# Placement of the Vector engine's iota table for the one-hot rows of peer_route

A Trainium2 kernel in raw Bass, reviewed for correctness before it was run.

## The reference

~~~python
import math, functools
import jax, jax.numpy as jnp
from jax import lax
import numpy as np
D_MODEL = 1024
BATCH = 1
SEQ = 1024
DEPTH = 1
DEC_BATCH = 8
DEC_SEQ = 4
PAST_LEN = 2048
PAGE_SIZE = 128
HEAD_DIM = 64
MIX_WIDTH = D_MODEL
DIFF_HEADS = MIX_WIDTH // (4 * HEAD_DIM)
DIFF_WIDTH = DIFF_HEADS * 2 * HEAD_DIM
DIL_WIDTH = MIX_WIDTH - DIFF_WIDTH
DIL_HEADS = DIL_WIDTH // HEAD_DIM
DIL_CONFIGS = ((128, 1), (512, 4), (2048, 16))
MAX_WINDOW = max(w for w, _ in DIL_CONFIGS)
PROJ_WIDTH = 3 * DIFF_WIDTH + 3 * DIL_WIDTH
ROPE_THETA = 10000.0
ATTN_SCALE = HEAD_DIM ** -0.5
Q_BLOCK = 128
N_KEYS = 128
N_EXPERTS = N_KEYS * N_KEYS
PEER_HEADS = 8
PEER_QDIM = 256
PEER_TOPK = 16
PEER_BLOCK = 128
NORM_EPS = 1e-6
SUBLN_EPS = 1e-5
NEG_INF = -1e30
kernel_name = "hymba_diffattn_dilated_peer_adaln_step"
def _rmsnorm(x, g, eps=NORM_EPS):
    xf = x.astype(jnp.float32)
    y = xf * lax.rsqrt(jnp.mean(xf * xf, axis=-1, keepdims=True) + eps) * g.astype(jnp.float32)
    return y.astype(x.dtype)
def _rope(x, pos):
    half = x.shape[-1] // 2
    inv = ROPE_THETA ** (-jnp.arange(half, dtype=jnp.float32) / half)
    ang = pos.astype(jnp.float32)[:, None] * inv[None, :]
    shape = (1, ang.shape[0]) + (1,) * (x.ndim - 3) + (half,)
    cos = jnp.cos(ang).reshape(shape)
    sin = jnp.sin(ang).reshape(shape)
    xf = x.astype(jnp.float32)
    x1, x2 = xf[..., :half], xf[..., half:]
    return jnp.concatenate([x1 * cos - x2 * sin, x2 * cos + x1 * sin], axis=-1).astype(x.dtype)
def _modulation(c, w, b):
    m = jax.nn.silu(c) @ w + b
    return [t[:, None, :] for t in jnp.split(m, 6, axis=-1)]
def _modulate(h, shift, scale):
    return h * (1.0 + scale) + shift
def _project(h, w_in, pos):
    B, S, _ = h.shape
    p = h @ w_in
    cuts = [DIFF_WIDTH, 2 * DIFF_WIDTH, 3 * DIFF_WIDTH, 3 * DIFF_WIDTH + DIL_WIDTH, 3 * DIFF_WIDTH + 2 * DIL_WIDTH]
    qa, ka, va, qb, kb, vb = jnp.split(p, cuts, axis=-1)
    qa = _rope(qa.reshape(B, S, DIFF_HEADS, 2, HEAD_DIM), pos)
    ka = _rope(ka.reshape(B, S, DIFF_HEADS, 2, HEAD_DIM), pos)
    va = va.reshape(B, S, DIFF_HEADS, 2 * HEAD_DIM)
    qb = _rope(qb.reshape(B, S, DIL_HEADS, HEAD_DIM), pos)
    kb = _rope(kb.reshape(B, S, DIL_HEADS, HEAD_DIM), pos)
    vb = vb.reshape(B, S, DIL_HEADS, HEAD_DIM)
    return qa, ka, va, qb, kb, vb
def _diff_lambda(lam, layer):
    lam_init = 0.8 - 0.6 * math.exp(-0.3 * layer)
    lf = lam.astype(jnp.float32)
    lam_full = jnp.exp(jnp.sum(lf[0] * lf[1])) - jnp.exp(jnp.sum(lf[2] * lf[3])) + lam_init
    return lam_full, lam_init
def _diff_combine(s, mask, v, lam):
    p = jax.nn.softmax(jnp.where(mask, s, NEG_INF), axis=-1)
    a = p[:, :, 0] - lam * p[:, :, 1]
    return jnp.einsum('bhqk,bkhe->bqhe', a, v.astype(jnp.float32))
def _diff_attn_prompt(q, k, v, lam):
    B, S, H, _, Dh = q.shape
    nb = S // Q_BLOCK
    qblocks = q.reshape(B, nb, Q_BLOCK, H, 2, Dh).swapaxes(0, 1)
    kpos = jnp.arange(S)
    def one(args):
        qblk, start = args
        s = jnp.einsum('bqhcd,bkhcd->bhcqk', qblk, k).astype(jnp.float32) * ATTN_SCALE
        qpos = start + jnp.arange(Q_BLOCK)
        return _diff_combine(s, kpos[None, :] <= qpos[:, None], v, lam)
    o = lax.map(one, (qblocks, jnp.arange(nb) * Q_BLOCK))
    return o.swapaxes(0, 1).reshape(B, S, H, 2 * Dh)
def _diff_attn_sample(q, k_new, v_new, k_pool, v_pool, page_table, lam):
    DB, DS, H, _, Dh = q.shape
    past = page_table.shape[1] * k_pool.shape[1]
    kp = k_pool[page_table].reshape(DB, past, H, 2, Dh)
    vp = v_pool[page_table].reshape(DB, past, H, 2 * Dh)
    k_all = jnp.concatenate([kp, k_new], axis=1)
    v_all = jnp.concatenate([vp, v_new], axis=1)
    s = jnp.einsum('bqhcd,bkhcd->bhcqk', q, k_all).astype(jnp.float32) * ATTN_SCALE
    mask = jnp.arange(past + DS)[None, :] <= past + jnp.arange(DS)[:, None]
    return _diff_combine(s, mask, v_all, lam)
def _dilated_prompt(q, k, v, window, dil):
    B, S, H, Dh = q.shape
    span = window // dil
    L = S // dil
    nb = -(-L // span)
    Lp = nb * span
    def split(a):
        return a.reshape(B, L, dil, H, Dh).transpose(0, 2, 1, 3, 4)
    qs = jnp.pad(split(q), ((0, 0), (0, 0), (0, Lp - L), (0, 0), (0, 0))).reshape(B, dil, nb, span, H, Dh)
    pad_k = ((0, 0), (0, 0), (span, Lp - L), (0, 0), (0, 0))
    kr = jnp.pad(split(k), pad_k).reshape(B, dil, nb + 1, span, H, Dh)
    vr = jnp.pad(split(v), pad_k).reshape(B, dil, nb + 1, span, H, Dh)
    kb = jnp.concatenate([kr[:, :, :-1], kr[:, :, 1:]], axis=3)
    vb = jnp.concatenate([vr[:, :, :-1], vr[:, :, 1:]], axis=3)
    s = jnp.einsum('brnqhd,brnkhd->brnqhk', qs, kb).astype(jnp.float32) * ATTN_SCALE
    qi = jnp.arange(span)[:, None]
    kk = jnp.arange(2 * span)[None, :]
    rel = kk - qi
    blk = jnp.arange(nb)[:, None, None]
    valid = (rel >= 0) & (rel <= span) & (blk * span + kk - span >= 0)
    s = jnp.where(valid[None, None, :, :, None, :], s, NEG_INF)
    m = jnp.max(s, axis=-1)
    p = jnp.exp(s - m[..., None])
    l = jnp.sum(p, axis=-1)
    o = jnp.einsum('brnqhk,brnkhd->brnqhd', p, vb.astype(jnp.float32)) / l[..., None]
    def merge(a):
        a = a.reshape((B, dil, Lp) + a.shape[4:])[:, :, :L]
        a = jnp.moveaxis(a, 1, 2)
        return a.reshape((B, S) + a.shape[3:])
    return merge(o), merge(m), merge(l)
def _dilated_sample(q, k_all, v_all, buf_len, window, dil):
    DS = q.shape[1]
    span = window // dil
    idx = buf_len + jnp.arange(DS)[:, None] - dil * jnp.arange(span + 1)[None, :]
    valid = idx >= 0
    idx = jnp.maximum(idx, 0)
    kg = k_all[:, idx]
    vg = v_all[:, idx]
    s = jnp.einsum('bqhd,bqjhd->bqhj', q, kg).astype(jnp.float32) * ATTN_SCALE
    s = jnp.where(valid[None, :, None, :], s, NEG_INF)
    m = jnp.max(s, axis=-1)
    p = jnp.exp(s - m[..., None])
    l = jnp.sum(p, axis=-1)
    o = jnp.einsum('bqhj,bqjhd->bqhd', p, vg.astype(jnp.float32)) / l[..., None]
    return o, m, l
def _combine_branches(branches):
    M = functools.reduce(jnp.maximum, [m for _, m, _ in branches])
    ws = [l * jnp.exp(m - M) for _, m, l in branches]
    den = functools.reduce(jnp.add, ws)
    num = functools.reduce(jnp.add, [w[..., None] * o for (o, _, _), w in zip(branches, ws)])
    return num / den[..., None]
def _mix_out(oa, ob, subln_g, lam_init, w_o, dtype):
    B, S = oa.shape[:2]
    oa = _rmsnorm(oa, subln_g, SUBLN_EPS) * (1.0 - lam_init)
    o = jnp.concatenate([oa.reshape(B, S, DIFF_WIDTH), ob.reshape(B, S, DIL_WIDTH)], axis=-1).astype(dtype)
    return o @ w_o
def _peer(h, wq, keys, u_tab, v_tab):
    B, S, D = h.shape
    t = h.reshape(B * S, D)
    T = t.shape[0]
    Tp = -(-T // PEER_BLOCK) * PEER_BLOCK
    t = jnp.pad(t, ((0, Tp - T), (0, 0)))
    def one(tb):
        q = (tb @ wq).reshape(PEER_BLOCK, PEER_HEADS, 2, PEER_QDIM // 2)
        s = jnp.einsum('thcd,hcnd->thcn', q, keys).astype(jnp.float32)
        sv, si = lax.top_k(s, PEER_TOPK)
        cand = sv[:, :, 0, :, None] + sv[:, :, 1, None, :]
        cv, ci = lax.top_k(cand.reshape(PEER_BLOCK, PEER_HEADS, PEER_TOPK * PEER_TOPK), PEER_TOPK)
        i1 = jnp.take_along_axis(si[:, :, 0], ci // PEER_TOPK, axis=-1)
        i2 = jnp.take_along_axis(si[:, :, 1], ci % PEER_TOPK, axis=-1)
        e = i1 * N_KEYS + i2
        g = jax.nn.softmax(cv, axis=-1)
        a = jax.nn.gelu(jnp.einsum('td,thkd->thk', tb, u_tab[e]).astype(jnp.float32), approximate=False)
        return jnp.einsum('thk,thkd->td', (g * a).astype(tb.dtype), v_tab[e])
    out = lax.map(one, t.reshape(Tp // PEER_BLOCK, PEER_BLOCK, D))
    return out.reshape(Tp, D)[:T].reshape(B, S, D)
def setup_inputs(seed: int = 0) -> dict:
    key = jax.random.key(seed)
    ks = jax.random.split(key, 24)
    f32 = jnp.float32
    n_pages = PAST_LEN // PAGE_SIZE
    n_used = DEC_BATCH * n_pages
    n_pool = n_used + max(1, n_used // 4)
    win_buf = min(MAX_WINDOW, PAST_LEN)
    def nrm(k, shape, s=1.0):
        return jax.random.normal(k, shape, f32) * s
    page_table = jax.random.permutation(ks[6], n_pool)[:n_used].reshape(DEC_BATCH, n_pages).astype(jnp.int32)
    return {
        "x_prompt": nrm(ks[0], (BATCH, SEQ, D_MODEL)),
        "x_sample": nrm(ks[1], (DEC_BATCH, DEC_SEQ, D_MODEL)),
        "cache_k_diff": nrm(ks[2], (DEPTH, n_pool, PAGE_SIZE, DIFF_HEADS, 2 * HEAD_DIM)),
        "cache_v_diff": nrm(ks[3], (DEPTH, n_pool, PAGE_SIZE, DIFF_HEADS, 2 * HEAD_DIM)),
        "state_k_win": nrm(ks[4], (DEPTH, DEC_BATCH, win_buf, DIL_HEADS, HEAD_DIM)),
        "state_v_win": nrm(ks[5], (DEPTH, DEC_BATCH, win_buf, DIL_HEADS, HEAD_DIM)),
        "page_table": page_table,
        "c_prompt": nrm(ks[7], (BATCH, D_MODEL)),
        "c_sample": nrm(ks[8], (DEC_BATCH, D_MODEL)),
        "ada_w": nrm(ks[9], (DEPTH, D_MODEL, 6 * D_MODEL), D_MODEL ** -0.5),
        "ada_b": nrm(ks[10], (DEPTH, 6 * D_MODEL), 0.01),
        "norm_attn_g": 1.0 + nrm(ks[11], (DEPTH, D_MODEL), 0.01),
        "norm_ffn_g": 1.0 + nrm(ks[12], (DEPTH, D_MODEL), 0.01),
        "w_in": nrm(ks[13], (DEPTH, D_MODEL, PROJ_WIDTH), D_MODEL ** -0.5),
        "w_o": nrm(ks[14], (DEPTH, MIX_WIDTH, D_MODEL), MIX_WIDTH ** -0.5),
        "diff_lambda": nrm(ks[15], (DEPTH, 4, HEAD_DIM), 0.1),
        "diff_subln_g": 1.0 + nrm(ks[16], (DEPTH, 2 * HEAD_DIM), 0.01),
        "peer_wq": nrm(ks[17], (DEPTH, D_MODEL, PEER_HEADS * PEER_QDIM), D_MODEL ** -0.5),
        "peer_keys": nrm(ks[18], (DEPTH, PEER_HEADS, 2, N_KEYS, PEER_QDIM // 2), (PEER_QDIM // 2) ** -0.5),
        "peer_u": nrm(ks[19], (DEPTH, N_EXPERTS, D_MODEL), D_MODEL ** -0.5),
        "peer_v": nrm(ks[20], (DEPTH, N_EXPERTS, D_MODEL), PEER_HEADS ** -0.5),
        "final_norm_g": 1.0 + nrm(ks[21], (D_MODEL,), 0.01),
    }
def reference(x_prompt, x_sample, cache_k_diff, cache_v_diff, state_k_win, state_v_win, page_table,
              c_prompt, c_sample, ada_w, ada_b, norm_attn_g, norm_ffn_g, w_in, w_o, diff_lambda,
              diff_subln_g, peer_wq, peer_keys, peer_u, peer_v, final_norm_g):
    B, S, _ = x_prompt.shape
    DB, DS, _ = x_sample.shape
    past = page_table.shape[1] * cache_k_diff.shape[2]
    buf_len = state_k_win.shape[2]
    pos_p = jnp.arange(S)
    pos_s = past + jnp.arange(DS)
    xp, xs = x_prompt, x_sample
    kdp, vdp, kwp, vwp, kds, vds, kws, vws = [], [], [], [], [], [], [], []
    for l in range(DEPTH):
        lam, lam_init = _diff_lambda(diff_lambda[l], l)
        mp = _modulation(c_prompt, ada_w[l], ada_b[l])
        ms = _modulation(c_sample, ada_w[l], ada_b[l])
        hp = _modulate(_rmsnorm(xp, norm_attn_g[l]), mp[0], mp[1])
        qa, ka, va, qb, kb, vb = _project(hp, w_in[l], pos_p)
        oa = _diff_attn_prompt(qa, ka, va, lam)
        ob = _combine_branches([_dilated_prompt(qb, kb, vb, w, d) for w, d in DIL_CONFIGS])
        xp = xp + mp[2] * _mix_out(oa, ob, diff_subln_g[l], lam_init, w_o[l], xp.dtype)
        wlen = min(MAX_WINDOW, S)
        kdp.append(ka.reshape(B, S, DIFF_HEADS, 2 * HEAD_DIM))
        vdp.append(va)
        kwp.append(kb[:, S - wlen:])
        vwp.append(vb[:, S - wlen:])
        hs = _modulate(_rmsnorm(xs, norm_attn_g[l]), ms[0], ms[1])
        qa, ka, va, qb, kb, vb = _project(hs, w_in[l], pos_s)
        oa = _diff_attn_sample(qa, ka, va, cache_k_diff[l], cache_v_diff[l], page_table, lam)
        k_all = jnp.concatenate([state_k_win[l], kb], axis=1)
        v_all = jnp.concatenate([state_v_win[l], vb], axis=1)
        ob = _combine_branches([_dilated_sample(qb, k_all, v_all, buf_len, w, d) for w, d in DIL_CONFIGS])
        xs = xs + ms[2] * _mix_out(oa, ob, diff_subln_g[l], lam_init, w_o[l], xs.dtype)
        keep = min(MAX_WINDOW, buf_len + DS)
        kds.append(ka.reshape(DB, DS, DIFF_HEADS, 2 * HEAD_DIM))
        vds.append(va)
        kws.append(k_all[:, buf_len + DS - keep:])
        vws.append(v_all[:, buf_len + DS - keep:])
        xp = xp + mp[5] * _peer(_modulate(_rmsnorm(xp, norm_ffn_g[l]), mp[3], mp[4]),
                                peer_wq[l], peer_keys[l], peer_u[l], peer_v[l])
        xs = xs + ms[5] * _peer(_modulate(_rmsnorm(xs, norm_ffn_g[l]), ms[3], ms[4]),
                                peer_wq[l], peer_keys[l], peer_u[l], peer_v[l])
    y_prompt = _rmsnorm(xp, final_norm_g)
    y_sample = _rmsnorm(xs, final_norm_g)
    return (y_prompt, y_sample, jnp.stack(kdp), jnp.stack(vdp), jnp.stack(kwp), jnp.stack(vwp),
            jnp.stack(kds), jnp.stack(vds), jnp.stack(kws), jnp.stack(vws))
_drawn_inputs = setup_inputs
def setup_inputs(seed=0):
    import zlib
    import numpy as np
    out = dict(_drawn_inputs(seed))
    spreads = {}
    factors = {'ada_b': 3.217,
     'norm_attn_g': 6.442,
     'norm_ffn_g': 23.991,
     'diff_subln_g': 38.915,
     'final_norm_g': 29.862}
    for name, (base, spread) in spreads.items():
        noise = np.random.default_rng([zlib.crc32(name.encode()), seed]).standard_normal(out[name].shape)
        drawn = base * np.exp(spread * noise) if base else spread * noise
        out[name] = __import__('jax').numpy.asarray(drawn.astype(out[name].dtype))
    for name, factor in factors.items():
        out[name] = (out[name] * factor).astype(out[name].dtype)
    return out
~~~

## The kernel before

This version passed the check below.

Parts that the change does not touch are left out, as marked.

~~~python
import math
from contextlib import ExitStack
import concourse.bass as bass
import numpy as np
from concourse import mybir
ACT = mybir.ActivationFunctionType
ALU = mybir.AluOpType
AX = mybir.AxisListType
F32 = mybir.dt.float32
F32R = mybir.dt.float32r
U32 = mybir.dt.uint32
I32 = mybir.dt.int32
ds = bass.ds
P = 128
D = 1024
KC = D // P
TP = 1024
NT = TP // P
NSEQ, SQ = 8, 4
TS = NSEQ * SQ
T = TP + TS
GROUP = 512
PROJ = 6 * GROUP
HD = 64
CH = GROUP // P
PAST = 2048
PAGES = PAST // P
NCOND = 1 + NSEQ
NMOD = 6 * KC
SCALE = HD ** -0.5
NEG = -1e30
LAM_INIT = 0.8 - 0.6 * math.exp(-0.3 * 0)
EPS, SUBLN_EPS = 1e-6, 1e-5
NK = 128
PH = 8
TOPK = 16
NHC = 2 * PH
SHIFT1, SCALE1, GATE1, SHIFT2, SCALE2, GATE2 = range(6)
ND = 5
DT = ND * P
NBD, WD = 2, DT // 2
GTK = T - DT
GP = NT - ND
STEPS = GP * P + TS
class Steps:
    def __init__(self, nc, name):
        self.sem, self.base, self.n, self.per = nc.alloc_semaphore(name), 0, 0, 0
# ... lines 48 to 61 left out
def host_tables():
    half = HD // 2
    inv = (np.float32(10000.0) ** (-np.arange(half, dtype=np.float32) / np.float32(half))).astype(np.float32)
    pos = np.concatenate([np.arange(TP), np.tile(PAST + np.arange(SQ), NSEQ)]).astype(np.float32)
# ... lines 66 to 82 left out
    return {
# ... lines 84 to 88 left out
        "t_gsel": np.tile(np.eye(TS, dtype=np.float32), (P // TS, 1)),
# ... lines 90 to 93 left out
def project(nc, io, keep):
    ORDER = (5, 4, 2, 1, 0, 3)
    ROPE = (4, 1, 0, 3)
    UNITS = 6 * (NT + 1)
    BANKS = 4
    RAW = 3
    HALF = KC // 2
    PHASES = 3
    BLOCKS = NMOD // PHASES
    CUT = 4 * P
    NSMALL = 12
    SIDE = 2
    ADA_AT = {1: 2, 2: 13}
    RING = 8
    with ExitStack() as ctx:
        def sb(name, shape, dt=F32):
            return ctx.enter_context(nc.sbuf_tensor(name, shape, dt))
# ... lines 111 to 134 left out
        pj = ctx.enter_context(nc.psum_tensor("p_pj", [P, BANKS, GROUP], F32))
        pT = ctx.enter_context(nc.psum_tensor("p_pT", [P, 512], F32))
        pM = ctx.enter_context(nc.psum_tensor("p_pM", [P, GROUP], F32))
        pX = ctx.enter_context(nc.psum_tensor("p_pX", [P, CH, P], F32))
        small_in = nc.alloc_semaphore("p_small_in")
        rope_in = nc.alloc_semaphore("p_rope_in")
        x_in = [nc.alloc_semaphore(f"p_x_in{k}") for k in range(KC)]
        raw_in = [nc.alloc_semaphore(f"p_raw_in{u}") for u in range(RAW)]
        silu_done = nc.alloc_semaphore("p_silu_done")
        ones_done = nc.alloc_semaphore("p_ones_done")
        turned = nc.alloc_semaphore("p_turned")
        turned_out = nc.alloc_semaphore("p_turned_out")
        lam_exp = nc.alloc_semaphore("p_lam_exp")
        lam_sum = nc.alloc_semaphore("p_lam_sum")
        lam_one = nc.alloc_semaphore("p_lam_one")
        lam_all = nc.alloc_semaphore("p_lam_all")
        ada_used = nc.alloc_semaphore("p_ada_used")
        row_out = nc.alloc_semaphore("p_row_out")
        row_turned = nc.alloc_semaphore("p_row_turned")
        mod_out = nc.alloc_semaphore("p_mod_out")
        squared = nc.alloc_semaphore("p_squared")
        summed = nc.alloc_semaphore("p_summed")
        mean_done = nc.alloc_semaphore("p_mean_done")
        root_done = nc.alloc_semaphore("p_root_done")
        whi_done = nc.alloc_semaphore("p_whi_done")
        wlo_done = nc.alloc_semaphore("p_wlo_done")
        h_done = nc.alloc_semaphore("p_h_done")
        hi_done = nc.alloc_semaphore("p_hi_done")
        lo_done = nc.alloc_semaphore("p_lo_done")
        late_done = nc.alloc_semaphore("p_late_done")
        late_hi = nc.alloc_semaphore("p_late_hi")
        late_lo = nc.alloc_semaphore("p_late_lo")
        proj_done = nc.alloc_semaphore("p_proj_done")
        side_read = nc.alloc_semaphore("p_side_read")
        side_out = nc.alloc_semaphore("p_side_out")
        rope_read = nc.alloc_semaphore("p_rope_read")
        rope_rows = nc.alloc_semaphore("p_rope_rows")
        v_rows = nc.alloc_semaphore("p_v_rows")
        stored = [nc.alloc_semaphore(f"p_stored{u}") for u in range(RING)]
        tail = nc.alloc_semaphore("p_tail")
# ... lines 175 to 198 left out
        with nc.Block() as block:
            @block.sync
            def _(sp):
# ... lines 202 to 250 left out
                sp.dma_start(keep.ident[:], io["t_ident"]).then_inc(small_in, 16)
                sp.dma_start(keep.iota[:], io["t_iota"]).then_inc(small_in, 16)
                sp.dma_start(keep.halves[:], io["t_halves"]).then_inc(small_in, 16)
                sp.dma_start(gsel[:], io["t_gsel"]).then_inc(small_in, 16)
# ... lines 255 to 348 left out
            def _(pe):
# ... lines 350 to 404 left out
                NR = NMOD + 3 * KC + 1
# ... lines 406 to 550 left out
WIN_SHARES = 28
WIN_SHARE = (PAST - SQ) // WIN_SHARES
# ... lines 553 to 563 left out
def prompt_attn(nc, io, keep):
    NB = NT
    CHUNKS = 2 * CH
    TILES = CHUNKS * NB
    LEAD = 3
    BANKS = 2
    with ExitStack() as ctx:
        def sb(name, shape, dt=F32):
            return ctx.enter_context(nc.sbuf_tensor(name, shape, dt))
# ... lines 573 to 576 left out
        S = sb("a_S", [P, LEAD, 2, TP])
        A = sb("a_A", [P, 2, 2, TP])
        AT = sb("a_AT", [P, 2, 2, NB, P])
# ... lines 580 to 583 left out
        pS = ctx.enter_context(nc.psum_tensor("a_pS", [P, 2, TP], F32))
        pT = ctx.enter_context(nc.psum_tensor("a_pT", [P, BANKS, 4, P], F32))
        pO = ctx.enter_context(nc.psum_tensor("a_pO", [P, 2, 512], F32))
        bias_in = nc.alloc_semaphore("a_bias_in")
        pages_in = nc.alloc_semaphore("a_pages_in")
        qk_in = [nc.alloc_semaphore(f"a_qk_in{u}") for u in range(2)]
        v_in = [nc.alloc_semaphore(f"a_v_in{u}") for u in range(2)]
        turned = nc.alloc_semaphore("a_turned")
        evicted = nc.alloc_semaphore("a_evicted")
        scored = nc.alloc_semaphore("a_scored")
        max_done = nc.alloc_semaphore("a_max_done")
        exp_done = nc.alloc_semaphore("a_exp_done")
        probs = nc.alloc_semaphore("a_probs")
        mixed = nc.alloc_semaphore("a_mixed")
        mixed_out = nc.alloc_semaphore("a_mixed_out")
        win_out = [nc.alloc_semaphore(f"a_win_out{u}") for u in range(2)]
# ... lines 600 to 786 left out
NBK = 3
W = T // NBK
WP = TP - 2 * W
def by_seq(ap):
    return ap.rearrange("p (b q) -> p b q", b=NSEQ)
def sample_attn(nc, io, keep):
    R = 2 * CH * SQ
    NB = P // R
    KEYS = PAST // NB
    PB = KEYS // P
    UNITS = 2 * NSEQ
    SW = KEYS + SQ
    with ExitStack() as ctx:
        def sb(name, shape, dt=F32):
            return ctx.enter_context(nc.sbuf_tensor(name, shape, dt))
# ... lines 802 to 808 left out
        S = sb("s_S", [P, SW])
        AT = sb("s_AT", [P, PB, P])
# ... lines 811 to 813 left out
        O = [room[:, u] for u in range(UNITS - 2)] + [keep.kv0[:, n, 0:GROUP] for n in range(2)]
# ... lines 815 to 819 left out
        J = keep.kv0[:, 4:6].rearrange("p a n -> p (a n)").rearrange("p (j n) -> p j n", j=4)
        wts = sb("s_wts", [P, NSEQ, 2])
        selw = keep.kv0[:, 2, 0:GROUP].rearrange("p (u r) -> p u r", u=UNITS)
        pJ = ctx.enter_context(nc.psum_tensor("s_pJ", [P, 4, 512], F32))
        pR = ctx.enter_context(nc.psum_tensor("s_pR", [P, 4, 512], F32))
# ... lines 825 to 828 left out
        NEW = KEYS
        TURNED = KEYS + SQ
        small_in = nc.alloc_semaphore("s_small_in")
        new_turned = nc.alloc_semaphore("s_new_turned")
        new_out = nc.alloc_semaphore("s_new_out")
        kv_in = [keep.kv0_in, nc.alloc_semaphore("s_kv1_in")]
        vnew_in = nc.alloc_semaphore("s_vnew_in")
        zeroed = nc.alloc_semaphore("s_zeroed")
        qd_done = nc.alloc_semaphore("s_qd_done")
        scored = nc.alloc_semaphore("s_scored")
        max_done = nc.alloc_semaphore("s_max_done")
        exp_done = nc.alloc_semaphore("s_exp_done")
        probs_turned = nc.alloc_semaphore("s_probs_turned")
        probs_out = nc.alloc_semaphore("s_probs_out")
        mixed = nc.alloc_semaphore("s_mixed")
        mixed_out = nc.alloc_semaphore("s_mixed_out")
        stats_turned = nc.alloc_semaphore("s_stats_turned")
        shifted = nc.alloc_semaphore("s_shifted")
        w_exp = nc.alloc_semaphore("s_w_exp")
        w_done = nc.alloc_semaphore("s_w_done")
        w_turned = nc.alloc_semaphore("s_w_turned")
        sel_done = nc.alloc_semaphore("s_sel_done")
        joined = nc.alloc_semaphore("s_joined")
        joined_out = nc.alloc_semaphore("s_joined_out")
        first_done = nc.alloc_semaphore("s_first_done")
        rows_turned = nc.alloc_semaphore("s_rows_turned")
        dve = Steps(nc, "s_dve")
        with nc.Block() as block:
# ... lines 857 to 879 left out
            def _(pe):
                pe.wait_ge(small_in, 48)
                for t in range(2):
                    for c in range(2 * CH):
                        g, n = c // CH, c % CH
                        col = (3 * g + t) * GROUP + n * P
                        tr = nc.tensor.transpose(pA[:, (t * 2 * CH + c) * TS:(t * 2 * CH + c + 1) * TS],
                                                 new[:, col:col + P], keep.ident[0:TS, 0:TS])
                tr.then_inc(new_turned, 1)
                pe.wait_ge(new_out, 1)
                pe.wait_ge(zeroed, 2)
                LOADS = (PAGES, NB)
# ... lines 892 to 942 left out
            def _(v):
# ... lines 944 to 955 left out
                def unit(b, g):
                    u = 2 * b + g
                    col = slice(u, u + 1)
                    v.wait_ge(scored, u + 1)
                    step(v, dve, nc.vector.tensor_tensor_reduce(S[:], pS[:, 0:SW], bias[:, g], SCALE, -3e38,
                                                                ALU.add, ALU.max, mx[:, col]))
                    nc.vector.tensor_scalar(nmx[:, col], mx[:, col], -1.0, None, ALU.mult).then_inc(max_done, 1)
                    if b + 1 < NSEQ:
                        queries(b + 1, g)
# ... lines 965 to 1004 left out
            def _(act):
                for u in range(UNITS):
                    col = slice(u, u + 1)
                    act.wait_ge(max_done, u + 1)
                    if u:
                        act.wait_ge(probs_turned, u)
                    nc.scalar.activation(S[:], S[:], ACT.Exp, bias=nmx[:, col], accum_out=sums[:, col]).then_inc(exp_done, 1)
                    act.wait_ge(probs_turned, u + 1)
                    nc.scalar.activation(AT[:], pT[:], ACT.Copy).then_inc(probs_out, 1)
# ... lines 1014 to 1018 left out
def mix_out(nc, io, keep):
    BLOCKS = (slice(DT, T), slice(0, WD), slice(WD, DT))
    NBL = len(BLOCKS)
    WIDE = GTK
    BANKS = 4
    OWN = GP * P
    UNITS = NBL * KC
    HEADS = list(range(CH, KC)) + list(range(CH))
    with ExitStack() as ctx:
        def sb(name, shape, dt=F32):
            return ctx.enter_context(nc.sbuf_tensor(name, shape, dt))
# ... lines 1030 to 1042 left out
        pj = ctx.enter_context(nc.psum_tensor("o_pj", [P, BANKS, 512], F32))
        pB = ctx.enter_context(nc.psum_tensor("o_pB", [P, BANKS, 512], F32))
        wo_in = [nc.alloc_semaphore(f"o_wo_in{u}") for u in range(2)]
        x_in = [nc.alloc_semaphore(f"o_x_in{n}") for n in range(KC)]
        head_squared = nc.alloc_semaphore("o_head_squared")
        head_summed = nc.alloc_semaphore("o_head_summed")
        head_mean = nc.alloc_semaphore("o_head_mean")
        head_root = nc.alloc_semaphore("o_head_root")
        head_rstd = nc.alloc_semaphore("o_head_rstd")
        spread = nc.alloc_semaphore("o_spread")
        normed = nc.alloc_semaphore("o_normed")
        ohi_done = nc.alloc_semaphore("o_ohi_done")
        olo_done = nc.alloc_semaphore("o_olo_done")
        whi_done = nc.alloc_semaphore("o_whi_done")
        wlo_done = nc.alloc_semaphore("o_wlo_done")
        mixed = nc.alloc_semaphore("o_mixed")
        added = nc.alloc_semaphore("o_added")
        squared = nc.alloc_semaphore("o_squared")
        summed = nc.alloc_semaphore("o_summed")
        mean_done = nc.alloc_semaphore("o_mean_done")
        rooted = nc.alloc_semaphore("o_rooted")
        scaled_done = nc.alloc_semaphore("o_scaled_done")
        hi_done = nc.alloc_semaphore("o_hi_done")
        lo_done = nc.alloc_semaphore("o_lo_done")
        hg_done = nc.alloc_semaphore("o_hg_done")
        late_done = nc.alloc_semaphore("o_late_done")
        late_hi = nc.alloc_semaphore("o_late_hi")
        late_lo = nc.alloc_semaphore("o_late_lo")
        h_turned = nc.alloc_semaphore("o_h_turned")
        h_rows = nc.alloc_semaphore("o_h_rows")
        stored = nc.alloc_semaphore("o_stored")
        dve = Steps(nc, "o_dve")
        GSUB = NMOD + 3 * KC
# ... lines 1076 to 1352 left out
def peer_route(nc, io, keep):
    HALF = P // 2
    GT = 4
    SLOTS = 4
    BEST = 8
    NEAR, FEW = 4, 4
    CAND = NEAR * TOPK + (TOPK - NEAR) * FEW
    NGT = P // GT
    GROUPS = NGT // 2
    ORDER = list(range(ND)) + [NT] + list(range(ND, NT))
    PLACE = {i: n for n, i in enumerate(ORDER)}
    SPOTS, OPEN = 32, 25
    LATE = len(ORDER) - ND
    spread_at = -(-ND // LATE) * NGT
    EXPS = tuple(NHC + 3 + 3 * i for i in range(ND))
    TURNS = (NHC + 5, NHC + 9)
    def rows_before(spot):
        return ND * NGT * spot // (SPOTS * LATE)
    WIDE = (GTK, DT)
    PER_TILE = WIN_SHARES // (ND - 1)
    COPY_EVERY = -(-NGT // PER_TILE)
    assert PER_TILE * (ND - 1) == WIN_SHARES and -(-NGT // COPY_EVERY) == PER_TILE
    with ExitStack() as ctx:
        def sb(name, shape, dt=F32):
            return ctx.enter_context(nc.sbuf_tensor(name, shape, dt))
        room = keep.OT[:].rearrange("p k t -> p (k t)")
        s, rest = (room[:, n * NHC * NK:(n + 1) * NHC * NK].rearrange("p (c n) -> p c n", n=NK) for n in range(2))
        hot1, hot2 = (room[:, n * NHC * NK:(n + 1) * NHC * NK].rearrange("p (s t n) -> p s t n", s=SLOTS, t=GT)
                      for n in range(2, 4))
        top = room[:, 4 * NHC * NK:4 * NHC * NK + NHC * TOPK].rearrange("p (c k) -> p c k", c=NHC)
# ... lines 1383 to 1393 left out
        off = sb("r_off", [P, 2, 2, NK])
        second = sb("r_second", [P, SLOTS, GT])
        wh = sb("q_wh", [P, 2, KC, P], F32R)
        wl = sb("q_wl", [P, 2, KC, P], F32R)
        pickTs = sb("r_pickT", [P, 2, 4, P])
        G = sb("r_G", [P, 2, NK, HALF])
# ... lines 1400 to 1404 left out
        S = spare[:, at0 + 2 * DT:at0 + 4 * DT].rearrange("p (u i n) -> p u i n", u=2, i=ND)
# ... lines 1406 to 1410 left out
        pp = ctx.enter_context(nc.psum_tensor("r_pp", [P, 512], F32))
        pG = ctx.enter_context(nc.psum_tensor("r_pG", [P, SLOTS, GT, NK], F32))
        pS = ctx.enter_context(nc.psum_tensor("q_pS", [P, 3, 4, NK], F32))
        pq = pG[:].rearrange("p s t n -> p s (t n)").rearrange("p (u b) n -> p u b n", u=2)
        wq_in = [nc.alloc_semaphore(f"q_wq_in{u}") for u in range(2)]
        keys_in = nc.alloc_semaphore("q_keys_in")
        hi_done = nc.alloc_semaphore("q_hi_done")
        lo_done = nc.alloc_semaphore("q_lo_done")
        queried = nc.alloc_semaphore("q_queried")
        q_out = nc.alloc_semaphore("q_out")
        scored = nc.alloc_semaphore("q_scored")
        s_out = nc.alloc_semaphore("q_s_out")
        s_stored = [nc.alloc_semaphore(f"q_s_stored{u}") for u in range(2)]
        s_in = nc.alloc_semaphore("r_s_in")
        s_used = nc.alloc_semaphore("r_s_used")
        s_seen = nc.alloc_semaphore("q_s_seen")
        shifted = nc.alloc_semaphore("r_shifted")
        exp_done = nc.alloc_semaphore("r_exp_done")
        picked = nc.alloc_semaphore("r_picked")
        pick_turned = nc.alloc_semaphore("r_pick_turned")
        pick_out = nc.alloc_semaphore("r_pick_out")
        hot1_done = nc.alloc_semaphore("r_hot1_done")
        hot2_done = nc.alloc_semaphore("r_hot2_done")
        off_done = nc.alloc_semaphore("r_off_done")
        last_done = nc.alloc_semaphore("r_last_done")
        spread = nc.alloc_semaphore("r_spread")
        g_out = nc.alloc_semaphore("r_g_out")
        g_stored = keep.g_stored
        sample_done = nc.alloc_semaphore("r_sample_done")
        second_done = nc.alloc_semaphore("r_second_done")
        dve = Steps(nc, "r_dve")
        gview = io["s_g"].rearrange("n j i t -> n j (i t)")
        def stores(x):
            return 32 * ((x - NHC) // 2 + 1)
        def pick_of(i):
            return picks[:, i] if i < ND else pick_late[:]
        def turned_at(i):
            banks = [pp[:]] + [pS[:, n].rearrange("p t n -> p (t n)") for n in (2, 0, 1)]
            return banks[i % len(banks)]
        def width(i):
            return P if i < NT else TS
        with nc.Block() as block:
            @block.sync
            def _(sp):
                def weights(x):
                    sp.dma_start(wq[:, x % 2], io["wq_t"][x % NHC]).then_inc(wq_in[x % 2], 16)
                def load(n):
                    i = ORDER[ND + n]
                    if n:
                        sp.wait_ge(s_used, n)
                    sp.dma_start(s[0:width(i)], io["s_s"][i * P:i * P + width(i)]).then_inc(s_in, 16)
                for x in range(2):
                    weights(x)
                sp.dma_start(keysT, io["keys_t"]).then_inc(keys_in, 16)
                for x in range(2 * NHC):
                    c = x % NHC
                    if x + 2 < 2 * NHC:
                        sp.wait_ge(lo_done, x + 1)
                        weights(x + 2)
                    if x >= NHC:
                        sp.wait_ge(s_out, x + 1)
                        sp.dma_start(io["s_s"][DT:TP, c].rearrange("(i p) n -> p i n", p=P), S[:, x % 2, 0:GP]
                                     ).then_inc(s_stored[x % 2], 16)
                        sp.dma_start(io["s_s"][TP:T, c], S[0:TS, x % 2, GP]).then_inc(s_stored[x % 2], 16)
                for u in range(2):
                    sp.wait_ge(s_stored[u], stores(2 * NHC - 2 + u))
                def store(i):
                    for h in range(2):
                        sp.wait_ge(g_out, NGT * i + GROUPS * (h + 1))
                        sp.dma_start(gview[2 * i + h], G[:, h].rearrange("p i t -> p (i t)")).then_inc(g_stored[h], 16)
                load(0)
                for i in range(ND):
                    if i + 1 < LATE:
                        load(i + 1)
                    store(i)
            @block.vector
            def _(v):
                def rows(i, g):
                    pickT = pickTs[:, i % 2]
                    v.wait_ge(pick_out, i + 1)
                    if NGT * i + g >= SLOTS:
                        v.wait_ge(spread, NGT * i + g - SLOTS + 1)
                    for t in range(GT - 1):
                        col = slice(GT * g + t, GT * g + t + 1)
                        x = nc.vector.tensor_scalar(hot1[:, g % SLOTS, t], keep.iota[:], pickT[:, 0, col], pickT[:, 2, col],
                                                    ALU.is_equal, ALU.mult)
                    x.then_inc(hot1_done, 1)
                def firsts(x):
                    v.wait_ge(s_out, x + 1)
                    for lo in (0, BEST):
                        for i in range(ND):
                            y = nc.vector.max(tops[:, i, x, lo:lo + BEST], (left if lo else S[:, x % 2])[:, i])
                        step(v, dve, y)
                        for i in range(ND):
                            y = nc.vector.max_index(ats[:, i, x, lo:lo + BEST].bitcast(U32), tops[:, i, x, lo:lo + BEST],
                                                    (left if lo else S[:, x % 2])[:, i])
                            if lo == 0:
                                y = nc.vector.match_replace(left[:, i], tops[:, i, x, 0:BEST], S[:, x % 2, i], -3e38)
                        if lo == 0:
                            y.then_inc(s_seen, 1)
                            v.wait_ge(s_seen, x + 1)
                        else:
                            step(v, dve, y)
                def search(i, between):
                    w, n = width(i), PLACE[i] - ND
                    v.wait_ge(s_in, 16 * n + 16)
                    for lo in (0, BEST):
                        src = s if lo == 0 else rest
                        for c in range(NHC):
                            x = nc.vector.max(top[0:w, c, lo:lo + BEST], src[0:w, c])
# ... lines 1521 to 1535 left out
                def join(i, top, at, atf, between):
# ... lines 1537 to 1582 left out
                    for c in range(2):
                        eq = (sums if c == 0 else other)[0:w].rearrange("p h (k a) -> p h k a", k=TOPK)
                        step(v, dve, nc.vector.tensor_tensor(
                            eq, keep.iota[0:w, 0:TOPK].unsqueeze(1).unsqueeze(1).to_broadcast([w, PH, TOPK, TOPK]),
                            partf[0:w, c].rearrange("p (h k) -> p h k", h=PH).unsqueeze(3)
                            .to_broadcast([w, PH, TOPK, TOPK]), ALU.is_equal))
# ... lines 1589 to 1611 left out
                    else:
                        x.then_inc(sample_done, 1)
                    out = (keep.g_w[:, t * P:(t + 1) * P] if w == P else keep.s_w[:]).rearrange("p (h k) -> p h k", h=PH)
                    x = nc.vector.tensor_tensor(out, wgt, scale, ALU.mult)
                    if w == P:
                        step(v, dve, x)
                    else:
                        x.then_inc(sample_done, 1)
                def weights(i):
                    wgt, scale = total(i)
                    nc.vector.tensor_tensor(wgt, wgt, scale, ALU.mult).then_inc(picked, 1)
                def turn(i):
                    v.wait_ge(pick_turned, i + 1)
                    if i >= 2:
                        v.wait_ge(spread, NGT * (i - 1))
                    pickT = pickTs[:, i % 2]
                    turned = turned_at(i)
                    nc.vector.tensor_copy(pickT[:, 0:3], turned[:, 0:3 * P].rearrange("p (n t) -> p n t", n=3))
                    nc.vector.tensor_scalar(pickT[:, 3], turned[:, 2 * P:3 * P], -1.0, None, ALU.mult).then_inc(pick_out, 1)
                    v.wait_ge(pick_out, i + 1)
                for x in range(NHC):
                    firsts(x)
                for i in range(ND):
                    join(i, tops[:, i], ats[:, i].bitcast(U32), ats[:, i], lambda: None)
                    weights(i)
                made, spots = [0], [0]
                def between():
                    spots[0] += 1
                    for n in range(made[0], rows_before(spots[0])):
                        if n % NGT == 0:
                            turn(n // NGT)
                        rows(n // NGT, n % NGT)
                    made[0] = rows_before(spots[0])
                for i in ORDER[ND:]:
                    search(i, between)
                    gather_list(i)
                assert spots[0] == SPOTS * LATE and made[0] == ND * NGT
            @block.scalar
            def _(act):
                def scores_away(x):
                    u, dense = x % 2, x < NHC
                    act.wait_ge(scored, x + 1)
                    if 2 <= x < NHC + 2:
                        act.wait_ge(s_seen, x - 1)
                    elif x >= 2:
                        act.wait_ge(s_stored[u], stores(x - 2))
                    if dense:
                        nc.scalar.activation(S[:, u, 0:4], pS[:, u], ACT.Copy)
                        nc.scalar.activation(S[:, u, 4], pS[:, 2, 0], ACT.Copy).then_inc(s_out, 1)
                    else:
                        nc.scalar.activation(S[:, u, 0:GP], pS[:, u, 0:GP], ACT.Copy)
# ... lines 1663 to 1686 left out
                def make(i, g):
                    u, pickT = g % SLOTS, pickTs[:, i % 2]
                    act.wait_ge(pick_out, i + 1)
                    col = slice(GT * g + GT - 1, GT * g + GT)
                    for n in range(2):
                        x = nc.scalar.activation(off[:, n, g % 2], keep.iota[:], ACT.Abs, scale=-1.0, bias=pickT[:, n, col])
                    x.then_inc(off_done, 1)
                    act.wait_ge(off_done, NGT * i + g + 1)
                    if NGT * i + g >= SLOTS:
                        act.wait_ge(spread, NGT * i + g - SLOTS + 1)
                    nc.scalar.activation(hot1[:, u, GT - 1], off[:, 0, g % 2], ACT.Relu, scale=pickT[:, 3, col],
                                         bias=pickT[:, 2, col])
                    nc.scalar.activation(hot2[:, u, GT - 1], off[:, 1, g % 2], ACT.Relu, scale=-1.0,
                                         bias=keep.ones[:, 0:1]).then_inc(last_done, 1)
                def leave(i, g):
# ... lines 1702 to 1705 left out
                    elif g == GROUPS:
                        act.wait_ge(pick_turned, ND)
                    nc.scalar.activation(G[:, h, :, at:at + GT], pG[:, g % SLOTS].rearrange("p t i -> p i t"),
                                         ACT.Copy).then_inc(g_out, 1)
                for g in range(SLOTS):
                    make(0, g)
                for i in range(ND):
                    for g in range(NGT):
# ... lines 1714 to 1716 left out
                        leave(i, g)
                        ahead = NGT * i + g + SLOTS
                        if ahead < ND * NGT:
                            make(ahead // NGT, ahead % NGT)
# ... lines 1721 to 1728 left out
            def _(pool):
# ... lines 1730 to 1737 left out
                for i in range(ND):
                    pickT = pickTs[:, i % 2]
                    pool.wait_ge(pick_out, i + 1)
                    for q in range(NGT // SLOTS):
                        g0 = SLOTS * q
                        done = NGT * i + g0
                        if done:
                            pool.wait_ge(hot2_done, done)
                        nc.gpsimd.tensor_copy(second[:].rearrange("p s t -> p (s t)"),
                                              pickT[:, 1, GT * g0:GT * (g0 + SLOTS)]).then_inc(second_done, 1)
                        pool.wait_ge(second_done, NGT // SLOTS * i + q + 1)
                        for u in range(SLOTS):
                            if done + u >= SLOTS:
                                pool.wait_ge(spread, done + u - SLOTS + 1)
                            for t in range(GT - 1):
                                x = nc.gpsimd.tensor_scalar(hot2[:, u, t], keep.iota[:], second[:, u, t:t + 1], None,
                                                            ALU.is_equal)
                            x.then_inc(hot2_done, 1)
# ... lines 1756 to 1761 left out
            def _(pe):
# ... lines 1763 to 1803 left out
                for i in range(ND):
                    for g in range(NGT):
                        u, done = g % SLOTS, NGT * i + g
                        pe.wait_ge(hot1_done, done + 1)
                        pe.wait_ge(hot2_done, done + 1)
                        pe.wait_ge(last_done, done + 1)
                        if done >= SLOTS:
                            pe.wait_ge(g_out, done - SLOTS + 1)
                        else:
                            pe.wait_ge(q_out, 2 * NHC)
                        for t in range(GT):
                            x = nc.tensor.matmul(pG[:, u, t], hot2[:, u, t], hot1[:, u, t], start=True, stop=True)
                        x.then_inc(spread, 1)
                        if i == 0 and g in (SLOTS, SLOTS + 1):
                            pe.wait_ge(s_out, 2 * NHC)
                            turn(2 + g - SLOTS)
                        if i == 0 and g == 2 * SLOTS:
                            pe.wait_ge(pick_out, 1)
                            turn(ND - 1)
CQ = 4
NQ = NK // CQ
DOTS = CQ * NBD
OUTS = NBD * KC
RING = 5
HEAD = 768
SUMS = 2
def peer_experts(nc, io, keep):
    with ExitStack() as ctx:
        def sb(name, shape, dt=F32):
            return ctx.enter_context(nc.sbuf_tensor(name, shape, dt))
# ... lines 1834 to 1846 left out
        G = keep.rest[:, 0:4 * DT].rearrange("p (u h n) -> p u h n", u=2, h=2 * ND)
# ... lines 1848 to 1852 left out
        pa = ctx.enter_context(nc.psum_tensor("e_pa", [P, 2, 512], F32))
        po = ctx.enter_context(nc.psum_tensor("e_po", [P, SUMS, 512], F32))
        pY = ctx.enter_context(nc.psum_tensor("e_pY", [P, D], F32))
        h = ctx.enter_context(nc.psum_tensor("e_h", [P, D], F32))
        u_in = [nc.alloc_semaphore(f"e_u_in{u}") for u in range(2)]
        v_in = [nc.alloc_semaphore(f"e_v_in{u}") for u in range(2)]
        g_in = [nc.alloc_semaphore(f"e_g_in{u}") for u in range(2)]
        uv_in = [nc.alloc_semaphore(f"e_uv_in{u}") for u in range(RING)]
        h_in = nc.alloc_semaphore("e_h_in")
        uh_done = nc.alloc_semaphore("e_uh_done")
        ul_done = nc.alloc_semaphore("e_ul_done")
        vh_done = nc.alloc_semaphore("e_vh_done")
        vl_done = nc.alloc_semaphore("e_vl_done")
        dotted = nc.alloc_semaphore("e_dotted")
        gelu_done = nc.alloc_semaphore("e_gelu_done")
        p_done = nc.alloc_semaphore("e_p_done")
        ph_done = nc.alloc_semaphore("e_ph_done")
        pl_done = nc.alloc_semaphore("e_pl_done")
        summed = nc.alloc_semaphore("e_summed")
        added = nc.alloc_semaphore("e_added")
        h_ready = nc.alloc_semaphore("e_h_ready")
        row_dotted = nc.alloc_semaphore("e_row_dotted")
        row_gelu = nc.alloc_semaphore("e_row_gelu")
        row_weighed = nc.alloc_semaphore("e_row_weighed")
        row_added = nc.alloc_semaphore("e_row_added")
        grow_done = nc.alloc_semaphore("e_grow_done")
        grow_out = nc.alloc_semaphore("e_grow_out")
        held = nc.alloc_semaphore("e_held")
        uview = io["peer_ut"]
        vview = io["peer_uv"].rearrange("(c e) d -> c e d", e=NK)[:, :, D:2 * D]
        V_AT = (0, 2, 4, 5)
        NR = 2 * STEPS // NQ
        assert NR * NQ == 2 * STEPS
        BESIDE = (2, 2, 2, 1, 2, 1, 1, 0) + (0,) + (1,) * (OUTS - 1)
# ... lines 1887 to 2157 left out
def finish(nc, io, keep):
    with ExitStack() as ctx:
        def sb(name, shape, dt=F32):
            return ctx.enter_context(nc.sbuf_tensor(name, shape, dt))
# ... lines 2162 to 2168 left out
        pg = ctx.enter_context(nc.psum_tensor("f_pg", [P, 2, 512], F32))
        ps = ctx.enter_context(nc.psum_tensor("f_ps", [P, NBK, 512], F32))
        pt = ctx.enter_context(nc.psum_tensor("f_pt", [P, 2, 512], F32))
        x_in = nc.alloc_semaphore("f_x_in")
        rows_in = nc.alloc_semaphore("f_rows_in")
        rows_turned = nc.alloc_semaphore("f_rows_turned")
        added = nc.alloc_semaphore("f_added")
        squared = nc.alloc_semaphore("f_squared")
        summed = nc.alloc_semaphore("f_summed")
        mean_done = nc.alloc_semaphore("f_mean_done")
        rooted = nc.alloc_semaphore("f_rooted")
        normed = nc.alloc_semaphore("f_normed")
        turned = nc.alloc_semaphore("f_turned")
        y_out = [nc.alloc_semaphore(f"f_y_out{n}") for n in range(2)]
        stored = [nc.alloc_semaphore(f"f_stored{n}") for n in range(2)]
        dve = Steps(nc, "f_dve")
        GF = NMOD + 2 * KC
# ... lines 2186 to 2293 left out
def build(nc, io):
    keep = Keep()
    with ExitStack() as ctx:
        def sb(name, shape, dt=F32):
            return ctx.enter_context(nc.sbuf_tensor(name, shape, dt))
        keep.ident = sb("k_ident", [P, P])
        keep.ones = sb("k_ones", [P, P])
        keep.iota = sb("k_iota", [P, NK])
        keep.param = sb("k_param", [P, NMOD + 3 * KC + 1])
        keep.mod = sb("k_mod", [P, NMOD, NCOND])
# ... lines 2304 to 2308 left out
        keep.kv0_in = nc.alloc_semaphore("k_kv0_in")
        run_stage(nc, io, keep, project)
        with nc.sbuf_tensor("k_pages", [1, NSEQ * PAGES], I32) as keep.pages, \
                nc.sbuf_tensor("k_kv0", [P, PAGES, 2 * GROUP], F32) as keep.kv0:
# ... lines 2313 to 2323 left out
        keep.g_stored = [nc.alloc_semaphore(f"k_g_stored{n}") for n in range(2)]
        keep.spread_out = nc.alloc_semaphore("k_spread_out")
        keep.idx_out = nc.alloc_semaphore("k_idx_out")
        keep.win_out = nc.alloc_semaphore("k_win_out")
        with ExitStack() as few:
            keep.hi_g = few.enter_context(nc.sbuf_tensor("k_hi_g", [P, KC, GTK], F32R))
            keep.lo_g = few.enter_context(nc.sbuf_tensor("k_lo_g", [P, KC, GTK], F32R))
# ... lines 2331 to 2335 left out
INPUTS = ["x_prompt", "x_sample", "state_k_win", "state_v_win", "page_table",
          "c_prompt", "c_sample", "ada_w", "ada_b", "norm_attn_g", "norm_ffn_g", "w_in", "diff_lambda",
          "diff_subln_g", "final_norm_g"]
OUTPUTS = {
# ... lines 2340 to 2345 left out
SCRATCH = {"s_proj": (T, PROJ), "s_x": (P, KC, T), "s_s": (T, NHC, NK), "s_g": (2 * ND, NK, NK, P // 2),
           "s_h": (GP + 1, P, D), "s_go": (GP + 1, P, D)}
def kernel(**inputs):
# ... lines 2349 to 2362 left out
    io = {name: nc.dram_tensor(name, a.shape, mybir.dt.from_np(a.dtype), kind="ExternalInput").ap()
          for name, a in arrays.items()}
    for name, shape in OUTPUTS.items():
        io[name] = nc.dram_tensor(name, shape, F32, kind="ExternalOutput").ap()
    for name, shape in SCRATCH.items():
        io[name] = nc.dram_tensor(name, shape, F32).ap()
# ... lines 2369 to 2372 left out
~~~

## The change

The Vector engine builds three quarters of the `hot1` one-hot tiles by comparing a 0..127 ramp with per-token picks. The change keeps a copy of that ramp in PSUM, in the last quarter of `pp`, which the transposed picks leave free because they fill only the first `3 * P` columns. With a PSUM source, the fp32 `tensor_scalar` no longer qualifies for the two-port SBUF mode. It therefore stops locking GpSimd out of the shared port while the Pool engine builds `hot2`.

~~~diff
--- before.py
+++ after.py
@@ -1443,8 +1443,9 @@
         def stores(x):
             return 32 * ((x - NHC) // 2 + 1)
         def pick_of(i):
             return picks[:, i] if i < ND else pick_late[:]
+        iota = pp[:, 3 * P:4 * P]
         def turned_at(i):
             banks = [pp[:]] + [pS[:, n].rearrange("p t n -> p (t n)") for n in (2, 0, 1)]
             return banks[i % len(banks)]
         def width(i):
@@ -1491,9 +1492,9 @@
                     if NGT * i + g >= SLOTS:
                         v.wait_ge(spread, NGT * i + g - SLOTS + 1)
                     for t in range(GT - 1):
                         col = slice(GT * g + t, GT * g + t + 1)
-                        x = nc.vector.tensor_scalar(hot1[:, g % SLOTS, t], keep.iota[:], pickT[:, 0, col], pickT[:, 2, col],
+                        x = nc.vector.tensor_scalar(hot1[:, g % SLOTS, t], iota, pickT[:, 0, col], pickT[:, 2, col],
                                                     ALU.is_equal, ALU.mult)
                     x.then_inc(hot1_done, 1)
                 def firsts(x):
                     v.wait_ge(s_out, x + 1)
@@ -1633,8 +1634,9 @@
                     firsts(x)
                 for i in range(ND):
                     join(i, tops[:, i], ats[:, i].bitcast(U32), ats[:, i], lambda: None)
                     weights(i)
+                step(v, dve, nc.vector.tensor_copy(iota, keep.iota[:]))
                 made, spots = [0], [0]
                 def between():
                     spots[0] += 1
                     for n in range(made[0], rows_before(spots[0])):
~~~

## The check

The check is the build for the chip, then a run in the instruction-level simulator with its race detector on. The run must end, and the outputs must be finite and agree with the reference within bounds. The ways it can end:

A. it passes
B. a data race: two accesses to the same memory (SBUF, PSUM or DRAM) that nothing orders, a PSUM bank conflict among them
C. a semaphore race: a wait that different increments can meet, or an increment or clear that is not ordered with a wait and can change what the wait sees
D. deadlock or hang: instructions wait on each other for ever, whether the build finds the cycle, the simulator stops, or the run times out
E. NaN or inf turns up in an output or on the way
F. wrong values: finite, but they differ from the reference by more than the check allows
G. a read of memory that was never written or still holds another tile's data, or an access out of bounds
H. the build refuses the kernel: no space, an operand or instruction that the hardware rules do not allow, or a check of the builder such as low-precision accumulation
I. the chip stops the program with an error

## The review, before the run

**Legality.** `pp` is `[P, 512]` fp32, exactly one 2 KiB bank, and `3 * P:4 * P` lies inside it. VectorE may read one tensor operand from PSUM and may write fp32 there. The pointer scalars `pickT[:, 0, col]` and `pickT[:, 2, col]` stay in SBUF. No new space is allocated. Safe.

**First write and visibility.** `step(v, dve, nc.vector.tensor_copy(iota, keep.iota[:]))` runs after all `weights(i)` and before the first `between()`. The Vector engine waits for its own copy, so no read of unwritten PSUM and no stale same-engine read.

**Copy against the first transposes.** `turned_at(0)` is `pp`, and PE's early turns sit at `TURNS = (NHC + 5, NHC + 9)`. The copy has no direct wait on `pick_turned`. However, `weights(4)` should need the fifth exponential, which `EXPS` places at x = NHC + 15. By then ACT has waited for `scored` from PE work issued after turn 0. The copy should therefore follow turn 0 transitively, though the intervening lines are not shown. `turned_at(1)` is `pS[:, 2]`, another bank.

**Values.** The picks fill columns 0 to 383, as the read `turned[:, 0:3 * P]` shows. Nothing visible writes columns 384 to 511 except the copy. A transpose that starts a group clears written-bits over the bank but not data, so the ramp survives. Numerically the comparison is unchanged.

**Semaphore counts.** `hot1_done`, `spread`, `pick_out` and `picked` keep their increments and waits. The only addition is one `step` on `dve`, which counts itself. No new deadlock or semaphore race.

**Least trusted place: the second use of `pp` by PE.** `turned_at` cycles over four banks and `ND` is 5, so `turned_at(4)` is `pp` again. PE issues that turn in the middle of tile 0:

`if i == 0 and g == 2 * SLOTS:` / `pe.wait_ge(pick_out, 1)` / `turn(ND - 1)`

Before the change this wait was sufficient. Vector's only earlier use of `pp` was the eviction in `turn(0)`, and `pick_out >= 1` proves it finished. Now Vector reads the `pp` bank in every `rows(i, g)`.

- PE reaches `turn(4)` after its g = 8 matmuls, which waited for `hot1_done >= 9`. Rows 0 to 8 are therefore ordered before it.
- `rows(0, 9)` waits only for `spread >= 6`, `rows(0, 10)` for 7, `rows(0, 11)` for 8 and `rows(0, 12)` for 9.
- The ninth `spread` increment is on the g = 8 matmul, before `turn(4)`. Only `rows(0, 13)`, needing `spread >= 10`, is ordered after the transposes.
- Nothing orders the twelve `tensor_scalar` reads of rows 9 to 12 against PE's writes to the same bank and all four quadrants.

The pacing does not separate them either. `rows_before(spot)` is 160·spot // 128, which gives 8 at spot 7 and 10 at spot 8. Rows 8 and 9 are issued back to back, while PE is released by row 8 to run its four matmuls and then `turn(4)`.

The byte ranges are disjoint, but that does not help. The Trainium skill's PSUM page says a TensorE write and a VectorE read of one bank and quadrant collide even at disjoint columns, and asks for guarding by bank. The rest of the kernel follows that rule: each `pG` slot is a whole bank, and the dense scores give the fifth tile `pS[:, 2, 0]` without alternating columns inside the bank. A race detector that works by bank should report this pair. If it compares only bytes, the run would pass with correct values.

A repair would keep the ramp in a bank that PE does not write while `rows` runs, or move `turn(4)` off `pp`.

Chances: A 0.13, B 0.79, C 0.01, D 0.01, E 0.01, F 0.02, G 0.01, H 0.01, I 0.01.

Forecast: B.

## The result

The version failed with a data race.

~~~text
PsumBankConflict: PSUM bank conflict (core 0): PE WRITE(r_pp) and the earlier DVE READ(r_pp) both use PSUM bank 0, partitions 0-31, and nothing orders them: the earlier instruction is DVE instruction #1923 and engine PE is only synchronized with DVE instructions through #1920. Two engines may not access one 2048-byte PSUM bank within the same 32-partition quadrant at the same time, reads included and whether or not their bytes overlap (here partitions 0-127 on DVE and 0-127 on PE): the bank is one single-ported RAM per partition and the hardware does not arbitrate. On trn2 the NEFF runs to completion and NRT reports TRAINIUM_NC_ERROR_TYPE_PSUM_COLLISION (NRT_EXEC_COMPLETED_WITH_ERR, code 1004), a colliding read can return corrupted data and a colliding Activation or DVE write is mostly dropped; measured for every pairing of a PE write, an Activation read or write and a DVE read or write in one block, clean across quadrants and across banks. Order the two with a semaphore wait, or put them on different banks. (neuron-cc's scheduler fences such pairs, in a pass concourse does not run; Tile serializes the accesses to each PSUM bank.)
Prior Instruction I-11443 : DVE TensorScalarPtr out=[dt.float32@k_OT_set+4864:[[8448, 128], [1, 128]]] in=[dt.float32@r_pp_set+384:[[512, 128], [1, 128]], dt.float32@r_pickT_set+38:[[1024, 128], [1, 1]], dt.float32@r_pickT_set+294:[[1024, 128], [1, 1]]] op0=AluOpType.is_equal reverse0=False op1=AluOpType.mult reverse1=False apply_transpose=False is_tensor_scalar_addr=False is_scalar_tensor_tensor=False is_tensor_tensor_scan=False negate_second_output=False  update:S[r_hot1_done]++1
Current Instruction I-17122 :  PE Matmult wait:S[r_picked]>=5 out=[dt.float32@r_pp_set:[[512, 128], [1, 128]]] in=[dt.float32@k_ident_set:[[128, 128], [1, 128]], dt.float32@r_G_set+12288:[[16384, 128], [1, 128]]] start_tensor_calc=True stop_tensor_calc=True is_transpose=True tile_size=(128, 128) tile_position=(0, 0) 
~~~

## The repair

A later version passed the same check. Against the failing version:

~~~diff
--- before.py
+++ after.py
@@ -1438,19 +1438,19 @@
         g_stored = keep.g_stored
         sample_done = nc.alloc_semaphore("r_sample_done")
         second_done = nc.alloc_semaphore("r_second_done")
         dve = Steps(nc, "r_dve")
         gview = io["s_g"].rearrange("n j i t -> n j (i t)")
         def stores(x):
             return 32 * ((x - NHC) // 2 + 1)
         def pick_of(i):
             return picks[:, i] if i < ND else pick_late[:]
-        iota = pp[:, 3 * P:4 * P]
+        iota = pS[:, 2, 3]
         def turned_at(i):
             banks = [pp[:]] + [pS[:, n].rearrange("p t n -> p (t n)") for n in (2, 0, 1)]
             return banks[i % len(banks)]
         def width(i):
             return P if i < NT else TS
         with nc.Block() as block:
             @block.sync
             def _(sp):
                 def weights(x):
@@ -1629,18 +1629,19 @@
                     turned = turned_at(i)
                     nc.vector.tensor_copy(pickT[:, 0:3], turned[:, 0:3 * P].rearrange("p (n t) -> p n t", n=3))
                     nc.vector.tensor_scalar(pickT[:, 3], turned[:, 2 * P:3 * P], -1.0, None, ALU.mult).then_inc(pick_out, 1)
                     v.wait_ge(pick_out, i + 1)
                 for x in range(NHC):
                     firsts(x)
                 for i in range(ND):
                     join(i, tops[:, i], ats[:, i].bitcast(U32), ats[:, i], lambda: None)
                     weights(i)
+                v.wait_ge(pick_turned, 2)
                 step(v, dve, nc.vector.tensor_copy(iota, keep.iota[:]))
                 made, spots = [0], [0]
                 def between():
                     spots[0] += 1
                     for n in range(made[0], rows_before(spots[0])):
                         if n % NGT == 0:
                             turn(n // NGT)
                         rows(n // NGT, n % NGT)
                     made[0] = rows_before(spots[0])
~~~

## Which parts matter

Each of these was run through the same check:

- only the part of the repair at lines 1447 to 1447 (from `iota = pp[:, 3 * P:4 * P]`) of the failing version: passed the check
- only the part of the repair at lines 1638 to 1638 (from `step(v, dve, nc.vector.tensor_copy(iota, keep.iota[:]))`) of the failing version: failed with a data race, as before

## Why

**The fault.** `iota = pp[:, 3 * P:4 * P]` puts the ramp in the bank that PE uses again for the fifth turn. `turned_at` cycles over four banks and `ND` is 5, so `turned_at(4)` is `pp`. The columns differ, because the picks fill 0 to 383 and the ramp 384 to 511. The bank and all four quadrants are the same.

PE writes the bank while Vector is still building rows:

`if i == 0 and g == 2 * SLOTS:`
`pe.wait_ge(pick_out, 1)`
`turn(ND - 1)`

Before the change, in the lines shown, Vector's only earlier use of `pp` was the eviction of turn 0, and `pick_out` covers that. After the change, every call of `rows` reads `pp` three times.

**How the message comes about.** The prior instruction writes `k_OT_set+4864`. `hot1` starts at 2·16·128 = 4096, and 4864 − 4096 = 768 = 512 + 256, so it is slot 1, t = 2. Its scalar sits at `r_pickT_set+38`, and 38 = 4·9 + 2, so g = 9 and t = 2. The trip is i = 0, since rows past (0, 12) need a `spread` count of 10, which PE reaches only after turn 4.

PE reached the turn after its g = 8 matmuls, which waited for `hot1_done` at 9, the last compare of row 8. That covers "through #1920". Row 9 adds three compares, which fits #1921 to #1923, the last carrying the `hot1_done` update. Row 9 itself needs only `spread` at 6. The PE instruction writes `r_pp_set` from column 0 as a transpose and waits for `r_picked` at 5, so it belongs to the fifth turn.

By the waits, rows 10 to 12 are exposed in the same way. The run stopped at this pair and does not show them.

**The repair.** `iota = pS[:, 2, 3]` removes the fault, and the run of that line alone passed. The bank `pS[:, 2]` belongs to `turned_at(1)`; turns 2, 3 and 4 go to `pS[:, 0]`, `pS[:, 1]` and `pp`. PE therefore has no turn left in the ramp's bank once `rows` is running. Columns 384 to 511 are free there too, since the picks fill the first 384 columns and the fifth tile's dense scores are read from `pS[:, 2, 0]`. This is a cure: the conflicting accesses are on different banks.

`v.wait_ge(pick_turned, 2)` does not cure it. Alone it failed as before, because it says nothing about turn 4. In the full repair it orders the ramp's copy after turn 1, which writes the new bank. The run without it passed, so the check did not need it. A transitive order is likely: `TURNS` places turn 1 at NHC + 9, and `EXPS` places the exponential for the fifth tile at NHC + 15. The lines that would prove this are left out.

**Not settled.** No run shows whether the outputs of the failing version would have been right, or whether the PSUM source saves time.

## On a chip

It would do harm on a chip whenever row 9's compares (or, by the waits, those of rows 10 to 12) overlap the transposes. The Trainium skill's page "PSUM — Partial Sum Buffer" says the hardware does not arbitrate, the run ends with status 1004 and colliding reads mostly return wrong data, disjoint columns included; a corrupted read of the ramp would give wrong one-hot tiles in `hot1`. Whether the two overlap in time on a real run is not shown.

## The review in hindsight

The review was right, and named the pair that the tool then reported. The deciding step was to follow `turned_at` past its four banks: "`turned_at(4)` is `pp` again". It then asked what the old wait still covered: "Before the change this wait was sufficient."

The counting held as well. It put rows 0 to 8 before the turn through `hot1_done >= 9` and left rows 9 to 12 unordered. The tool's prior instruction decodes to row 9, and its "through #1920" fits the end of row 8. The pacing arithmetic, rows 8 and 9 issued together at spot 8, fits a report whose DVE instruction is the last compare of row 9.

Its first suggested repair, a bank that PE does not write while `rows` runs, is what the passing version does. Its other suggestion, moving turn 4 off `pp`, was not run. No real flaw appears. The 0.13 left for a pass rested on whether the detector compares bytes or banks, and the message answers that: "reads included and whether or not their bytes overlap".

## What to carry to other kernels

When a long-lived table is parked in the unused columns of a PSUM bank, list every use of that bank by another engine, including the trip on which a rotating bank index wraps round. Free columns are not enough: on trn2 two engines must be ordered per bank and 32-partition quadrant, reads included. A wait that covered the bank's old last reader must be checked again when a new reader is added. A new wait at the table's first write does not by itself order its later reads against a later write of the bank that the wait says nothing about, as the run of that part alone shows.
